# A change to a kernel

A Trainium2 kernel in raw Bass. Each change is traced through the code before it is run; then its result is given, and at the end why.

## The inputs

From the reference program:

~~~python
D_MODEL = 1024
BATCH = 1
SEQ = 256
DEPTH = 1
HEAD_DIM = 64
BLOCK = 128
DIL_PATTERNS = ((128, 1), (512, 4), (2048, 16))
N_DIL_GROUPS = 3
DIL_HEADS_PER_GROUP = 8
DIL_HEADS = N_DIL_GROUPS * DIL_HEADS_PER_GROUP
DIL_WIDTH = DIL_HEADS * HEAD_DIM
DIL_MERGED = DIL_HEADS_PER_GROUP * HEAD_DIM
SWA_WINDOW = 128
SWA_Q_HEADS = 16
SWA_KV_HEADS = 2
SWA_Q_WIDTH = SWA_Q_HEADS * HEAD_DIM
SWA_KV_WIDTH = SWA_KV_HEADS * HEAD_DIM
IN_WIDTHS = (DIL_WIDTH, DIL_WIDTH, DIL_WIDTH, SWA_Q_WIDTH, SWA_KV_WIDTH, SWA_KV_WIDTH, D_MODEL, D_MODEL)
IN_WIDTH = sum(IN_WIDTHS)
MOE_GROUPS = 4
EXPERTS_PER_GROUP = 8
N_EXPERTS = MOE_GROUPS * EXPERTS_PER_GROUP
TOP_K = 2
D_EXPERT = 512
RMS_EPS = 1e-6
DEPTH_2 = 2
N_EVEN = (DEPTH_2 + 1) // 2
N_ODD = DEPTH_2 // 2
POOL_DIM = D_MODEL // 2
POOL_WINDOWS = (2, 4, 8, 16)
N_POOL_GROUPS = len(POOL_WINDOWS)
POOL_GROUP_DIM = POOL_DIM // N_POOL_GROUPS
MLA_HEADS = 8
QK_NOPE_DIM = 64
QK_ROPE_DIM = 32
QK_DIM = QK_NOPE_DIM + QK_ROPE_DIM
def setup_inputs(seed=0):
    out = dict(first_inputs(seed))
    for name, value in second_inputs(seed + 1).items():
        if name != "x":
            out[name + "_2"] = value
    return out
def setup_inputs(seed=0):
    import zlib
    import numpy as np
    out = dict(_drawn_inputs(seed))
    spreads = {}
    factors = {'b_group': 5.099,
     'b_router': 3.162,
     'ev_norm_2': 4.15,
     'ev_pool_scale_2': 4.615,
     'ev_q_norm_2': 8.0,
     'ev_kv_norm_2': 8.0,
     'od_norm_2': 6.097,
     'od_b_rgate_2': 8.0,
     'od_b_igate_2': 8.0,
     'xa_norm_x_2': 8.0,
     'xa_norm_mem_2': 8.0,
     'ffn_norm_2': 3.079,
     'final_norm_2': 2.782}
    for name, (base, spread) in spreads.items():
        noise = np.random.default_rng([zlib.crc32(name.encode()), seed]).standard_normal(out[name].shape)
        drawn = base * np.exp(spread * noise) if base else spread * noise
        out[name] = __import__('jax').numpy.asarray(drawn.astype(out[name].dtype))
    for name, factor in factors.items():
        out[name] = (out[name] * factor).astype(out[name].dtype)
    return out
~~~

## The kernel

This version passes the check below. Parts that the changes do not touch are left out, as marked.

~~~python
from contextlib import ExitStack
from itertools import product
import numpy as np
import concourse.bass as bass
from concourse import mybir
F32 = mybir.dt.float32
F32R = mybir.dt.float32r
I32 = mybir.dt.int32
ALU = mybir.AluOpType
ACT = mybir.ActivationFunctionType
AX = mybir.AxisListType
P = 128
T = 256
D = 1024
DC = D // P
HD = 64
GROUPS = ((128, 1), (512, 4), (2048, 16))
DIL_HEADS = 8
SWA_HEADS = 16
SWA_WINDOW = 128
# ... lines 21 to 27 stand in the diff
PASSES = TILES + TWICE
FEW = (PAIRS_OUT - 1) // (SLOTS // 2)
def passes(m):
    return (2 * m, 2 * m + 1) if m < TWICE else (m + TWICE,)
D_FF = 2816
MLA_H, NOPE, ROPE, QK = 8, 64, 32, 96
XA_H, XA_HD = 4, 256
EPS = 1e-6
# ... lines 36 to 41 stand in the diff
_at = 0
for _n, _c in (("g_mix", 8), ("g_ffn", 8), ("g_final", 8), ("ev_norm", 8), ("pool_scale", 4), ("q_norm", 2),
               ("kv_norm", 1), ("od_norm", 8), ("conv_w", 32), ("conv_b", 8), ("b_r", 8), ("b_i", 8), ("lam", 8),
# ... lines 45 to 48 left out
def shape_constants():
# ... lines 50 to 53 left out
    for window, dil in GROUPS:
        ok = (back >= 0) & (back <= (window // dil) * dil) & (back % dil == 0)
        pats.append(np.where(ok, back, 1e30))
    pats.append(np.where((back >= 0) & (back <= SWA_WINDOW - 1), back, 1e30))
# ... lines 58 to 81 left out
def build(nc, t, out):
    with ExitStack() as ctx:
        def sb(name, shape, dt=F32):
            return ctx.enter_context(nc.sbuf_tensor(name, shape, dt))
        def sem(name):
            return ctx.enter_context(nc.semaphore(name))
        arena_at = -(-nc.sbuf_base // 32) * 32
        arena = sb("arena", [P, 62 * T])
        def over(name, at, shape, dt):
            return nc.alloc_sbuf_tensor_at(name, shape, dt, offset=arena_at + 4 * at)
        raw = [sb(f"raw{i}", [P, UNIT]) for i in range(RAW)]
        whi = [sb(f"whi{i}", [P, UNIT], F32R) for i in range(HL)]
        wlo = [sb(f"wlo{i}", [P, UNIT], F32R) for i in range(HL)]
# ... lines 95 to 102 left out
        rows = sb("rows", [P, SWA_HEADS + N_GRP + N_EXP])
# ... lines 104 to 106 left out
        ps = ctx.enter_context(nc.psum_tensor("ps", [P, 8, 512], F32))
# ... lines 108 to 118 left out
        def area(at, *shape):
            n = int(np.prod(shape))
            v = arena[:, at:at + n]
            if len(shape) == 2:
                v = v.rearrange("p (a b) -> p a b", a=shape[0])
            elif len(shape) == 3:
                v = v.rearrange("p (a b c) -> p a b c", a=shape[0], b=shape[1])
            return v
# ... lines 127 to 134 left out
        route = area(50 * T, PAIRS_OUT + P + N_EXP + 1)
        row_no, before = route[:, 0:PAIRS_OUT], route[:, PAIRS_OUT:PAIRS_OUT + P]
        exp_no = route[:, PAIRS_OUT + P:PAIRS_OUT + P + N_EXP]
        place = route[0:N_EXP, PAIRS_OUT + P + N_EXP:]
# ... lines 139 to 152 left out
        table_i = area(58 * T + 720, PASSES + N_EXP).bitcast(I32)
        start_i, order_i = table_i[:, 0:PASSES], table_i[:, PASSES:]
# ... lines 155 to 162 stand in the diff
        got_h = [xh[:, 4 * b:4 * b + 4, :].rearrange("p a t -> p (a t)").rearrange("p (k s) -> p k s", k=DC)
                 for b in range(2)]
        got_l = [xl[:, 4 * b:4 * b + 4, :].rearrange("p a t -> p (a t)").rearrange("p (k s) -> p k s", k=DC)
# ... lines 166 to 176 left out
        xb = over("xb", 33 * T, [P, DC, 2, T], F32R)
# ... lines 178 to 182 left out
        early_h = over("early_h", 16 * T, [P, DC, T], F32R)
        early_l = over("early_l", 24 * T, [P, DC, T], F32R)
# ... lines 185 to 187 left out
        put = c2[:, T + QK:T + 3 * QK].rearrange("p (a b) -> p a b", a=2)
        freq = c2[:, T + 3 * QK:T + 3 * QK + 2]
# ... lines 190 to 203 stand in the diff
        dve_step = sem("dve_step")
        silu_done, hid_ready, ah_ready, al_ready = (sem("silu_done"), sem("hid_ready"),
                                                                sem("ah_ready"), sem("al_ready"))
        att_scored, att_biased, att_max, att_exp, att_probs = (sem("att_scored"), sem("att_biased"), sem("att_max"),
                                                               sem("att_exp"), sem("att_probs"))
        third_scored = sem("third_scored")
        att_turned, att_pt, att_mixed, att_out = sem("att_turned"), sem("att_pt"), sem("att_mixed"), sem("att_out")
        def sems(names):
            return [sem(n) for n in names.split()]
# ... lines 213 to 217 left out
        rows_chosen, gath_mm, gath_h, gath_l, tails_set, starts_there, win_h, win_l = sems(
            "rows_chosen gath_mm gath_h gath_l tails_set starts_there win_h win_l")
        store_go = sem("store_go")
        r_silu, r_hid, r_hid_mm, r_hid_h, r_hid_l, r_y, y_stored, y_scaled, y_summed, y_turned = sems(
            "r_silu r_hid r_hid_mm r_hid_h r_hid_l r_y y_stored y_scaled y_summed y_turned")
        y_landed = [sem(f"y_landed{a}") for a in range(4)]
        x_summed, sums_there = sem("x_summed"), sem("sums_there")
# ... lines 225 to 236 left out
        pool_step = sem("pool_step")
        mem_again = sem("mem_again")
        lam_abs, lam_exp, lam_scale, lru_half, lru_r, lru_i, lru_x, lru_a, lru_kept, lru_t, lru_t_max, lru_root = sems(
            "lam_abs lam_exp lam_scale lru_half lru_r lru_i lru_x lru_a lru_kept lru_t lru_t_max lru_root")
        left_out, right_out = sem("left_out"), sem("right_out")
        gain_landed, ident_there = sem("gain_landed"), sem("ident_there")
        fin_squared, fin_mean, fin_root, fin_col, fin_gained = sems("fin_squared fin_mean fin_root fin_col fin_gained")
        units = []
        def kview(w):
            return w.rearrange("(k p) n -> p k n", p=P)
        def cut(w, kc, step, n=None):
# ... lines 248 to 272 left out
        moe = len(units)
# ... lines 274 to 295 left out
        units.append((kview(t["ev_w_q_up_2"][0]), 2, 768))
        memory_weights(5)
        u_kvup = len(units)
        units.append((kview(t["ev_w_kv_up_2"][0]), 1, 1024))
        memory_weights(6)
        u_pool = len(units)
        units.append((t["ev_pool_w_2"][0].rearrange("g p n -> p g n"), 4, P))
# ... lines 303 to 308 left out
        for w in ("od_w_rgate_2", "od_w_igate_2"):
            units.append((t[w][0].rearrange("h (k p) n -> p (h k) n", p=P), DC, 256))
        u_kv.append([u_early])
        for a in range(1, 8):
            u_kv[1].append(len(units))
            units.append((kv_second[:, :, a * 256:a * 256 + 256], DC, 256))
        u_odo = cut(t["od_w_out_2"][0], DC, 256)
# ... lines 316 to 321 stand in the diff
            return units[u][1] * units[u][2] if units[u] else UNIT
        def score_bank(step, g):
            if step["kind"] == "dil":
# ... lines 325 to 327 left out
                elif g == 2:
                    bank, at = 1, step["head"] * T
            else:
                bank, at = g, step["qt"] * T if step["kind"] == "swa" else 0
# ... lines 332 to 339 stand in the diff
            if kind == "dil":
                sl = slopes(24)
                for pair, qt, head in product(range(DIL_HEADS // 2), range(2), range(2)):
# ... lines 343 to 345 left out
                        for g in range(3):
                            c = 4 * g + hh // 2
                            sc.append([(qd[lo:lo + HD, c, qt * P:qt * P + P], kd[lo:lo + HD, c, 0:nk])])
                            bi.append((g, float(sl[8 * g + hh]) * 8.0))
                            for kt in range(qt + 1):
                                pv.append((vd[:, kt, (8 * g + hh) * HD:(8 * g + hh + 1) * HD], g, kt))
                        steps.append(dict(nk=nk, qt=qt, scores=sc, bias=bi, merged=True, sink=None, scale=0.125,
                                          kind=kind, head=head, pv=[(lo, 0, pv)], last=hh % 2 == 1 and qt == 1,
                                          y=[qd[:, hh // 2, :]]))
            elif kind == "swa":
# ... lines 356 to 411 left out
        S = [scr[:, b * 768:(b + 1) * 768].rearrange("p (g k) -> p g k", g=3) for b in range(3)]
# ... lines 413 to 419 left out
        lc_h, lc_l = over("lc_h", 41 * T, [P, 4, T], F32R), over("lc_l", 45 * T, [P, 4, T], F32R)
        og_h, og_l = over("og_h", 54 * T, [P, DC, T], F32R), over("og_l", 25 * T, [P, DC, T], F32R)
# ... lines 422 to 427 left out
        @block.sync
        def _(sp):
# ... lines 430 to 448 stand in the diff
                with sp.Fori(0, (n - 1) // 2) as i:
                    load(p0 + 2, g(i, 1), i=i)
# ... lines 451 to 465 left out
            def expert(j, i=None):
                at = order_i[0:1, j:j + 1] if i is None else order_i[0:1, bass.ds(i * LOOP + j, 1)]
                return sp.value_load(at, min_val=0, max_val=N_EXP - 1)
            def load_experts(p0):
                sp.wait_ge(starts_there, 1)
# ... lines 471 to 505 left out
            while u < len(units):
# ... lines 507 to 513 left out
                else:
                    if u == u_ev[0]:
                        sp.wait_ge(y_stored, 16 * PASSES)
                    elif u == u_ev[1]:
                        for a in range(4):
                            sp.wait_ge(y_landed[a], 16)
                    load(u, units[u][0])
                    u += 1
                if u == RAW:
                    sp.dma_start(c1[:], t["const1"]).then_inc(consts_landed, 16)
                    sp.dma_start(rows[:, 0:16], t["sinks"].partition_broadcast(P)).then_inc(consts_landed, 16)
                    sp.dma_start(rows[:, 16:52], t["b_route"].partition_broadcast(P)).then_inc(consts_landed, 16)
            for tt in range(2):
                for half, done in ((0, left_out), (1, right_out)):
                    sp.wait_ge(done, tt + 1)
                    sp.dma_start(out[tt * P:tt * P + P, 512 * half:512 * half + 512],
                                 y_fin[:, tt, half, :]).then_inc(out_landed, 16)
            sp.wait_ge(out_landed, 64)
        @block.tensor
        def _(pe):
            st = dict(lin=0, sq=0, step=0, xl=0, y=0, fresh=False, third=0)
            def high_in(u, i=None, step=6):
                pe.wait_ge(hi_ready, (0 if i is None else i * step) + u + 1)
            def low_in(u, i=None, step=6):
                pe.wait_ge(lo_ready, (0 if i is None else i * step) + u + 1)
# ... lines 539 to 574 left out
            def feature_unit(u, hsrc=None, lsrc=None, half=None, bank=None):
                hsrc, lsrc = hsrc or xh, lsrc or xl
                _, kc, n = units[u]
# ... lines 578 to 597 left out
            def fourth_unit(u, part):
                _, kc, n = units[u]
# ... lines 600 to 609 left out
            def token_unit(u, part=None, parts=1):
                _, kc, n = units[u]
# ... lines 612 to 653 left out
            def opening(o, u, h, l, both=False, bank=5):
                kc, n = (units[u][1], units[u][2]) if units[u] else (DC, T)
# ... lines 656 to 788 left out
            def gated(p0, n, trio):
# ... lines 790 to 830 left out
                def x_by_rows():
                    pe.wait_ge(ident_there, 1)
                    split_in()
                    for tt in range(2):
                        for c in range(DC):
                            o = ps[:, 2 * tt + c // 4, (c % 4) * P:(c % 4) * P + P]
                            rows = slice(tt * P, tt * P + P)
# ... lines 838 to 888 left out
                    down(p0 + 3 * at + 1, at - 1, trio + at)
                    at += 1
# ... lines 891 to 904 stand in the diff
                    wh, wl = wview(whi, u, 4, 512), wview(wlo, u, 4, 512)
                    four = slice(4 * part, 4 * part + 4)
# ... lines 907 to 913 stand in the diff
                            pe.wait_ge(win_h, add + s - 1)
                            pe.wait_ge(win_l, add + s - 1)
                            if m < HEAVY:
                                pe.wait_ge(r_silu, s - 1)
                        h, l = rows[s]
                        o = ps[:, s % 2 + 2 * up, :]
                        for k in range(4):
                            nc.tensor.matmul(o, h[:, k, :], wh[:, k, :], start=part == 0 and k == 0, stop=False)
                            if m < HEAVY:
                                nc.tensor.matmul(o, l[:, k, :], wh[:, k, :], start=False, stop=False)
                    low_in(u, i, 6 * LOOP)
                    for s in passes(m):
                        for k in range(4):
                            mm = nc.tensor.matmul(ps[:, s % 2 + 2 * up, :], rows[s][0][:, k, :], wl[:, k, :], start=False,
# ... lines 928 to 933 left out
                def turn_hidden(m, i=None):
                    add = 0 if i is None else i * LOOP
                    first = passes(m)[0]
                    if m >= HEAVY:
                        pe.wait_ge(pair_out, add + m - HEAVY + 1)
# ... lines 939 to 955 left out
                def down(half, u, m, i=None):
# ... lines 957 to 969 left out
                    if half == 0:
                        pe.wait_ge(r_hid_l if m < HEAVY else r_hid_h, add + last + 1)
# ... lines 972 to 995 left out
                for c in range(4):
                    gather(c, False)
                pe.wait_ge(xl_ready, st["xl"])
                for c in range(4):
                    gather(c, True)
# ... lines 1001 to 1014 stand in the diff
                    tile(m)
                with pe.Fori(0, (TILES - HEAVY - 3) // LOOP) as i:
                    for m in range(HEAVY + 1, HEAVY + 1 + LOOP):
                        tile(m, i)
                for m in range(HEAVY + 1 + (TILES - HEAVY - 3) // LOOP * LOOP, TILES):
                    tile(m)
                turn_hidden(TILES - 1)
                down(0, p0 + 6 * TILES - 2, TILES - 1)
                down(1, p0 + 6 * TILES - 1, TILES - 1)
            o = lin_bank()
            wh, wl = wview(whi, 0, DC, 256), wview(wlo, 0, DC, 256)
# ... lines 1026 to 1286 left out
            def evo_unit(u):
                wh, wl = wview(whi, u, DC, 256), wview(wlo, u, DC, 256)
                to = lin_bank()
                blocks = [[(wh[:, k, b * P:b * P + P], wl[:, k, b * P:b * P + P], *evo_in(k)) for k in range(DC)]
                          for b in range(2)]
                high_first([to[:, b, :] for b in range(2)], blocks, u).then_inc(unit_used, 1)
# ... lines 1293 to 1415 left out
            for a in range(2):
                u = u_rg + a
                weights_in(u)
                wh, wl = wview(whi, u, DC, 256), wview(wlo, u, DC, 256)
# ... lines 1420 to 1438 left out
            gated(ffn[1][0], ffn[1][1], trio0[1])
        @block.scalar
# ... lines 1441 to 1452 stand in the diff
                    st["hi"] += 1
            def split_high(src, dst, used=None):
# ... lines 1455 to 1459 left out
                nc.scalar.activation(dst, src, ACT.Copy).then_inc(xh_ready, 1)
# ... lines 1461 to 1466 left out
            def high_pair(a, gain, high):
                for c in (2 * a, 2 * a + 1):
                    last = nc.scalar.activation(high[:, c, :], x[:, c, :], ACT.Copy, scale=vcol(gain, c))
# ... lines 1470 to 1534 left out
            def copy_turned(s, step, PT):
# ... lines 1536 to 1542 left out
                if n > 4:
                    last = nc.scalar.activation(PT[s % 2][:, 4:n, :],
                                                ps[:, 3, 0:(n - 4) * P].rearrange("p (b q) -> p b q", q=P), ACT.Copy)
# ... lines 1546 to 1556 left out
            def attend_two(PT, weights, fill_out):
# ... lines 1558 to 1564 left out
                    copy_turned(s + 1, steps_a[s + 1], PT)
                    if s:
                        fill_out(s // 2 - 1)
# ... lines 1568 to 1581 stand in the diff
                    nc.scalar.activation(sil[s % 2], ps[:, s % 2, :], ACT.Silu).then_inc(r_silu, 1)
                def gate_out(u, s, i=None):
                    act.wait_ge(unit_used, (0 if i is None else i * (6 * LOOP)) + u)
                    nc.scalar.activation(sil[s % 2], ps[:, s % 2, :], ACT.Copy)
                def up_out(u, s, i=None):
                    act.wait_ge(unit_used, (0 if i is None else i * (6 * LOOP)) + u)
                    nc.scalar.activation(hid[s % 2], ps[:, 2 + s % 2, :], ACT.Copy).then_inc(pair_out, 1)
# ... lines 1589 to 1591 left out
                def y_there(u, m, i=None):
                    act.wait_ge(unit_used, (0 if i is None else i * (6 * LOOP)) + u)
                    first, w = passes(m)[0], P if m < HEAVY else SLOTS
                    for s in passes(m):
# ... lines 1596 to 1598 left out
                        nc.scalar.activation(y_out[s % 2][0:w, :], ps[0:w, at:at + 2, :].rearrange("p b n -> p (b n)"),
                                             ACT.Copy).then_inc(r_y, 1)
                def hidden_high(m, i=None):
                    add, first = 0 if i is None else i * LOOP, passes(m)[0]
                    if m >= HEAVY:
                        act.wait_ge(r_hid, add + first + 1)
                        nc.scalar.activation(hid_h[first % 2][:, :, 0:SLOTS],
                                             hid[first % 2][:, 0:256].rearrange("p (k s) -> p k s", k=4),
                                             ACT.Copy).then_inc(r_hid_h, 1)
                        return
                    for s in passes(m):
                        act.wait_ge(r_hid_mm, add + s + 1)
                        nc.scalar.activation(hid_h[s % 2], ps[:, 6 + s - first, :].rearrange("p (k s) -> p k s", k=4),
                                             ACT.Copy).then_inc(r_hid_h, 1)
                def tile_twice(m):
                    u = p0 + 6 * m - 2
                    ahead = passes(m + 1)
                    row = [row_start(s) for s in ahead]
# ... lines 1617 to 1631 left out
                def tile(m, i=None):
# ... lines 1633 to 1636 left out
                    if more:
                        row = row_start(s + 1, i)
# ... lines 1639 to 1643 left out
                    if m > HEAVY:
# ... lines 1645 to 1661 left out
                hi(p0)
                for c in range(4, DC):
# ... lines 1664 to 1671 stand in the diff
                hi(p0 + 3)
                hi(p0 + 4)
# ... lines 1674 to 1676 left out
                for m in range(1, HEAVY + 2):
                    tile(m)
                with act.Fori(0, (TILES - HEAVY - 4) // LOOP) as i:
                    for m in range(HEAVY + 2, HEAVY + 2 + LOOP):
                        tile(m, i)
                for m in range(HEAVY + 2 + (TILES - HEAVY - 4) // LOOP * LOOP, TILES):
                    tile(m)
                u = p0 + 6 * TILES
                def mem_high(a):
                    for c in (2 * a, 2 * a + 1):
                        last = nc.scalar.activation(xh[:, c, :], mem_first[:, c, :], ACT.Copy, scale=vcol("xa_m0", c))
                    last.then_inc(xh_ready, 1)
                    st["split"] += 1
                y_there(u - 2, TILES - 2)
# ... lines 1691 to 1704 left out
            def y_scale(tt):
                act.wait_ge(y_landed[2 * tt], 16)
                first = y_back[:, 2 * tt, :]
                nc.scalar.activation(first, first, ACT.Copy, scale=gates[:, tt, 0:1]).then_inc(y_scaled, 1)
            def gated(p0, n, trio):
# ... lines 1710 to 1712 left out
                def high(j, ready, used=None, i=None):
# ... lines 1714 to 1716 left out
                    nc.scalar.activation(ah[:, 2 * (j % 2):2 * (j % 2) + 2, :],
                                         hid[j % 2].rearrange("p (c t) -> p c t", c=2), ACT.Copy).then_inc(ah_ready, 1)
# ... lines 1719 to 1727 left out
                if trio:
                    act.wait_ge(unit_used, p0)
                    nc.scalar.activation(xh[:], x[:], ACT.Copy).then_inc(xh_ready, 1)
# ... lines 1731 to 1753 left out
            nc.scalar.activation(sm[:, 2, 23:24], ones[:, 0:1], ACT.Sqrt)
            act.wait_ge(vec_landed, 16)
# ... lines 1756 to 1762 stand in the diff
            for b in range(4):
                nc.scalar.activation(hbuf[:, 2 * b:2 * b + 2, :], x[:, 2 * b:2 * b + 2, :],
# ... lines 1765 to 1770 left out
            def tokens_out(n):
# ... lines 1772 to 1775 left out
                for tt in range(2):
                    last = nc.scalar.activation(vd[:, tt, (n - 12) * 256:(n - 11) * 256],
                                                ps[:, 6 + m % 2, tt * T:(tt + 1) * T], ACT.Copy, scale=rcol[:, tt:tt + 1])
# ... lines 1779 to 1843 left out
            nc.scalar.activation(k_early, ps[:, 4, :].rearrange("p (c t) -> p c t", c=2),
                                 ACT.Copy).then_inc(kswap_or_early_there, 1)
# ... lines 1846 to 1905 left out
            nc.scalar.activation(mq[0:QK, :, :], ps[0:QK, 0:4, :].rearrange("p b (c t) -> p (b c) t", c=2),
                                 ACT.Copy).then_inc(mq_there, 1)
# ... lines 1908 to 1910 left out
            nc.scalar.activation(mk[0:NOPE, :, :], ps[0:NOPE, 0:4, :].rearrange("p b (c t) -> p (b c) t", c=2),
                                 ACT.Copy).then_inc(mk_there, 1)
            act.wait_ge(pooled_there, 1)
            act.wait_ge(unit_used, u_kvup + 1)
            nc.scalar.activation(mv, ps[:, 4:6, :], ACT.Copy).then_inc(kv_out, 1)
# ... lines 1916 to 1934 left out
            def high_m(c):
                st["split"] += 1
                act.wait_ge(att_mixed, base + 2 * c + 2)
                nc.scalar.activation(ah[:, c, :], ps[:, 4 + c % 2, 0:T], ACT.Copy).then_inc(xh_ready, 1)
# ... lines 1939 to 1946 left out
            nc.scalar.activation(xh[:, 0:4, :], ypool, ACT.Copy).then_inc(xh_ready, 1)
# ... lines 1948 to 1959 left out
            def cross(l):
# ... lines 1961 to 1968 left out
                def out_high(h):
                    act.wait_ge(att_mixed, base + 2 * h + 2)
                    nc.scalar.activation(xh[:, 2 * h:2 * h + 2, :], ps[:, 4 + h % 2, :].rearrange("p (c t) -> p c t", c=2),
                                         ACT.Copy).then_inc(xh_ready, 1)
# ... lines 1973 to 2063 left out
            def fin_right(tt):
                act.wait_ge(fin_col, tt + 1)
                act.wait_ge(fin_gained, 2 * tt + 2)
                nc.scalar.activation(y_fin[:, tt, 1, :], y_fin[:, tt, 1, :], ACT.Copy,
# ... lines 2068 to 2077 left out
        def _(dve):
            st = dict(lo=0, lin=0, step=0, split=0, norm=0, chain=0, y=0, sums=0, top=moe)
# ... lines 2080 to 2083 left out
                dve.wait_ge(dve_step, st["chain"])
            def lo(u, i=None, step=6):
                dve.wait_ge(hi_ready, (0 if i is None else i * step) + (u + 1))
# ... lines 2087 to 2093 stand in the diff
                    lo(st["lo"])
                    st["lo"] += 1
            def split_low(src, high, low, used=None):
# ... lines 2097 to 2100 left out
                v.tensor_tensor(low, src, high.bitcast(F32), ALU.subtract).then_inc(xl_ready, 1)
            def low_pair(a, gain, high, low):
                st["split"] += 1
                dve.wait_ge(xh_ready, st["split"])
                for c in (2 * a, 2 * a + 1):
                    last = v.scalar_tensor_tensor(out=low[:, c, :], in0=x[:, c, :], scalar=vcol(gain, c),
                                                  in1=high[:, c, :].bitcast(F32), op0=ALU.mult, op1=ALU.subtract)
                last.then_inc(xl_ready, 1)
            def split_lows(src, used=None, high=None, low=None):
                for k in range(0, DC, 2):
                    split_low(src[:, k:k + 2, :], (high or xh)[:, k:k + 2, :], (low or xl)[:, k:k + 2, :], used)
# ... lines 2112 to 2117 left out
            def norm(src, c, width, gain, dst=None, squared=False, done=None, at=0, bank=5, between=None,
# ... lines 2119 to 2125 left out
                to = hbuf if dst is None else dst
                high, low = parts or (xh, xl)
# ... lines 2128 to 2138 left out
            def root(width, to, bank=5, col=0):
# ... lines 2140 to 2142 left out
                v.reciprocal(to, to).then_inc(ms_ready, 1)
# ... lines 2144 to 2287 left out
            def attend_two(y_of, between):
# ... lines 2289 to 2304 left out
                out(n - 1)
                dve.wait_ge(att_out, st["y"])
# ... lines 2307 to 2322 stand in the diff
                def hidden_turned(s, i=None):
                    dve.wait_ge(r_silu, (0 if i is None else i * LOOP) + s + 1)
                    v.tensor_tensor(hid[s % 2][:, 0:256], ps[:, 6, 256:512], sil[s % 2][:, 0:256],
                                    ALU.mult).then_inc(r_hid, 1)
                def hidden_low(m, i=None):
                    add, first = 0 if i is None else i * LOOP, passes(m)[0]
                    if m >= HEAVY:
                        dve.wait_ge(r_hid_h, add + first + 1)
                        v.tensor_tensor(hid_l[first % 2][:, :, 0:SLOTS],
                                        hid[first % 2][:, 0:256].rearrange("p (k s) -> p k s", k=4),
                                        hid_h[first % 2][:, :, 0:SLOTS].bitcast(F32), ALU.subtract).then_inc(r_hid_l, 1)
                        return
                    for s in passes(m):
                        dve.wait_ge(r_hid_h, add + s + 1)
                        v.tensor_tensor(hid_l[s % 2], ps[:, 6 + s - first, :].rearrange("p (k s) -> p k s", k=4),
                                        hid_h[s % 2].bitcast(F32), ALU.subtract).then_inc(r_hid_l, 1)
                def tile_twice(m):
                    u = p0 + 6 * m - 2
                    ahead = passes(m + 1)
                    row = [row_start(s) for s in ahead]
# ... lines 2343 to 2348 left out
                    window(ahead[0], m + 1, row[0])
# ... lines 2350 to 2352 left out
                    for s, r in zip(ahead[1:], row[1:]):
                        window(s, m + 1, r)
                    lo(u + 6)
                    lo(u + 7)
                def tile(m, i=None):
# ... lines 2358 to 2360 left out
                    more = m < TILES - 1
                    if more:
                        row = row_start(s + 1, i)
                    lo(u + 2, i, 6 * LOOP)
                    if m > HEAVY:
                        hidden_turned(s - 1, i)
                    lo(u + 3, i, 6 * LOOP)
                    lo(u + 4, i, 6 * LOOP)
# ... lines 2369 to 2375 stand in the diff
                    lo(u + 6, i, 6 * LOOP)
                    if more:
# ... lines 2378 to 2380 left out
                lo(p0)
                lo(p0 + 1)
# ... lines 2383 to 2390 stand in the diff
                lo(p0 + 4)
                dve.wait_ge(first_done, 1)
# ... lines 2393 to 2396 left out
                for m in range(1, HEAVY + 2):
                    tile(m)
                with dve.Fori(0, (TILES - HEAVY - 4) // LOOP) as i:
                    for m in range(HEAVY + 2, HEAVY + 2 + LOOP):
                        tile(m, i)
                for m in range(HEAVY + 2 + (TILES - HEAVY - 4) // LOOP * LOOP, TILES):
                    tile(m)
                u = p0 + 6 * TILES
                def mem_low(a):
                    st["split"] += 1
                    dve.wait_ge(xh_ready, st["split"])
                    for c in (2 * a, 2 * a + 1):
                        last = v.scalar_tensor_tensor(out=xl[:, c, :], in0=mem_first[:, c, :], scalar=vcol("xa_m0", c),
                                                      in1=xh[:, c, :].bitcast(F32), op0=ALU.mult, op1=ALU.subtract)
# ... lines 2411 to 2430 left out
            def softplus():
                lam = vec[:, VECS["lam"][0]:VECS["lam"][0] + 8]
                row = lambda k: lsm[:, k, :]
                link(v.tensor_scalar(row(5), lam, -1.0, None, ALU.mult))
                v.tensor_tensor(row(0), row(5), lam, ALU.max).then_inc(lam_abs, 1)
# ... lines 2436 to 2448 left out
                v.tensor_scalar(row(7), row(4), LRU_C / 2, None, ALU.mult).then_inc(lam_scale, 1)
# ... lines 2450 to 2452 left out
            def gated(p0, n, trio, gain=None):
# ... lines 2454 to 2482 left out
                def low(j, g, used=None, i=None):
# ... lines 2484 to 2486 left out
                    v.tensor_tensor(al[:, 2 * (j % 2):2 * (j % 2) + 2, :],
                                    hid[j % 2].rearrange("p (c t) -> p c t", c=2),
                                    ah[:, 2 * (j % 2):2 * (j % 2) + 2, :].bitcast(F32),
                                    ALU.subtract).then_inc(al_ready, 1)
# ... lines 2491 to 2531 left out
            for q in range(4):
# ... lines 2533 to 2535 left out
                else:
                    dve.wait_ge(hi_ready, 1)
                cols = slice(512 * q, 512 * q + 512)
                v.tensor_tensor(wlo[0][:, cols], raw[0][:, cols], whi[0][:, cols].bitcast(F32),
                                ALU.subtract).then_inc(first_or_early_lo if q < 3 else lo_ready, 1)
# ... lines 2541 to 2668 left out
            v.tensor_tensor(col(4, 4), gl, wide(0, 4), ALU.subtract).then_inc(route_grp, 1)
# ... lines 2670 to 2680 left out
            v.tensor_tensor(col(23), col(22), col(20), ALU.subtract).then_inc(route_two, 1)
# ... lines 2682 to 2702 left out
            row = table_f[0:1, :]
# ... lines 2704 to 2709 left out
            v.tensor_copy(table_i[0:1, :], row).then_inc(starts_there, 1)
            v.tensor_tensor(both, ident[:, 0:SLOTS], ident[:, SLOTS:], ALU.add).then_inc(both_set, 1)
# ... lines 2712 to 2735 left out
            def fold(to, done):
                link(v.tensor_tensor(to[:, 0:4, :], to[:, 0:4, :], to[:, 4:8, :], ALU.add))
                link(v.tensor_tensor(to[:, 0:2, :], to[:, 0:2, :], to[:, 2:4, :], ALU.add))
                v.tensor_tensor(to[:, 0, :], to[:, 0, :], to[:, 1, :], ALU.add).then_inc(done, 1)
# ... lines 2740 to 2848 left out
            def low_m(c):
                st["split"] += 1
                dve.wait_ge(xh_ready, st["split"])
                v.tensor_tensor(al[:, c, :], ps[:, 4 + c % 2, 0:T], ah[:, c, :].bitcast(F32),
                                ALU.subtract).then_inc(xl_ready, 1)
# ... lines 2854 to 2870 left out
            def cross(l):
# ... lines 2872 to 2881 left out
                def out_low(h):
# ... lines 2883 to 2885 left out
                    v.tensor_tensor(xl[:, two, :], ps[:, 4 + h % 2, :].rearrange("p (c t) -> p c t", c=2),
                                    xh[:, two, :].bitcast(F32), ALU.subtract).then_inc(xl_ready, 1)
# ... lines 2888 to 3005 left out
        def _(pool):
# ... lines 3007 to 3015 left out
                pool.wait_ge(pool_step, st["step"])
            g = nc.gpsimd
# ... lines 3018 to 3025 stand in the diff
                return min(P, PAIRS_OUT // (m + 1) - part * P)
            def store(s, n):
                row = row_start(s)
# ... lines 3029 to 3033 left out
                pool.dma_start(compact[bass.ds(row, n), :], y_out[s % 2][0:n, :]).then_inc(y_stored, 16)
            pool.wait_ge(starts_there, 1)
            for m in range(TILES):
# ... lines 3037 to 3043 stand in the diff
            for tt in range(2):
                for k in range(2):
                    pool.indirect_dma_start(y_back[:, 2 * tt + k, :], None, compact[0:PAIRS_OUT, :],
                                            bass.IndirectOffsetOnAxis(rows_i[:, tt, k:k + 1], 0)).then_inc(y_landed[2 * tt + k], 16)
# ... lines 3048 to 3058 left out
            for dst, quarter in ((a1, 0.0), (a0, 0.25)):
                link(g.tensor_scalar(n, dst, float(1 / (2 * np.pi)), quarter, ALU.mult, ALU.add))
                link(g.tensor_scalar(n, n, magic, None, ALU.add))
                link(g.tensor_scalar(n, n, magic, None, ALU.subtract))
# ... lines 3063 to 3126 left out
~~~

## The check

Each version is built for the chip and then run in the instruction-level simulator with its race detector on. The run must end, and the outputs must be finite and agree with the reference within bounds. A version can fail by a data race, a semaphore race, a deadlock, NaN or inf, wrong values, a read of memory that it has not written, or a refusal by the build. The simulator fills memory that was never written with NaN and refuses most reads of bytes that still belong to an earlier tile.

## Change 1, to the kernel above

~~~diff
--- before.py
+++ after.py
@@ -21,7 +21,7 @@
 N_EXP, N_GRP, D_EXP = 32, 4, 512
 TILES = N_EXP
 PAIRS_OUT = 2 * T
-LOOP = 2
+LOOP = 4
 SLOTS = 64
 TWICE = (PAIRS_OUT - 1) // P
 HEAVY = (PAIRS_OUT - 1) // SLOTS
@@ -36,6 +36,7 @@
 LRU_C = 8.0
 FAR = -1e30
 RAW = 6
+DEEP = 8
 HL = 3
 UNIT = 2048
 VECS = {}
@@ -155,8 +156,10 @@
         both = area(58 * T + 960, SLOTS)
         zeros = area(60 * T + 320, P)
         WIDE = PAIRS_OUT + P
-        xc_h = over("xc_h", 0, [P, DC, WIDE], F32R)
-        xc_l = over("xc_l", 20 * T, [P, DC, WIDE], F32R)
+        xc = over("xc", 0, [P, DC, WIDE], F32)
+        first_h = over("first_h", 20 * T, [P, DC, 2 * P], F32R)
+        first_l = over("first_l", 28 * T, [P, DC, 2 * P], F32R)
+        raw += [area((20 + 8 * b) * T, UNIT) for b in range(DEEP - RAW)]
         chosen_rows = over("chosen_rows", 44 * T, [P, 2, PAIRS_OUT], F32R)
         y_out = [area(40 * T, D), area(54 * T, D)]
         y_back = area(24 * T, 4, D)
@@ -190,14 +193,14 @@
         icnt = c2[:, T + 3 * QK + 2:].rearrange("p (g t) -> p g t", g=4)
         posf = area(53 * T, T)
         mem_rstd = area(52 * T, T)
-        raw_landed = [sem(f"raw_landed{i}") for i in range(RAW)]
+        first_or_deep_landed = [sem(f"first_or_deep_landed{q}") for q in range(4)]
+        raw_landed = [sem(f"raw_landed{i}") for i in range(RAW)] + first_or_deep_landed[0:DEEP - RAW]
         hi_ready, lo_ready, unit_used = sem("hi_ready"), sem("lo_ready"), sem("unit_used")
         lin_evac = [sem("lin_evac0"), sem("lin_evac1")]
         x_landed = [sem(f"x_landed{b}") for b in range(4)]
         consts_landed, second_landed = sem("consts_landed"), sem("second_landed")
         vec_landed, out_landed, x_again = sem("vec_landed"), sem("out_landed"), sem("x_again")
         ones_set, first_squared = sem("ones_set"), sem("first_squared")
-        first_landed = [sem(f"first_landed{q}") for q in range(4)]
         first_or_early_hi, first_or_early_lo = sem("first_or_early_hi"), sem("first_or_early_lo")
         sq_ready, ss_ready, ms_ready, rstd_ready = sem("sq_ready"), sem("ss_ready"), sem("ms_ready"), sem("rstd_ready")
         h_ready, xh_ready, xl_ready = sem("h_ready"), sem("xh_ready"), sem("xl_ready")
@@ -316,6 +319,16 @@
         u_xa.append(second_attention(1))
         ffn.append(gated_ffn(1))
         trio0 = [0, ffn[0][1]]
+        deep_from, deep_to = moe + 12, moe + 6 * TILES
+        slot, landings, taken_by = [], [], []
+        uses, last_user = [0] * RAW + [1] * (DEEP - RAW), [None] * DEEP
+        for u in range(len(units)):
+            a = (u - deep_from) % DEEP if deep_from <= u < deep_to else None
+            slot.append(u % RAW if a is None else (deep_from + a) % RAW if a < RAW else a)
+            taken_by.append(last_user[slot[u]])
+            last_user[slot[u]] = u
+            uses[slot[u]] += u > 0
+            landings.append(16 * uses[slot[u]])
         def wview(buf, u, kc, n):
             return buf[u % HL][:, 0:kc * n].rearrange("p (k n) -> p k n", k=kc)
         def usize(u):
@@ -332,8 +345,8 @@
                 if step["kind"] in ("xa", "mla"):
                     bank, at = step["qt"], g * step["nk"]
             return ps[:, bank, at:at + step["nk"]]
-        def gather_bank(c, low):
-            return c if low else 4 + c % 4
+        def gather_bank(c):
+            return 4 + c if c < 4 else 2 + (c - 4)
         compact = nc.dram_tensor("compact_y", (WIDE, D), F32, kind="Internal").ap()
         def attention(kind, l=0):
             steps = []
@@ -430,19 +443,21 @@
             sp.dma_start(vec[:, 0:NV], t["vecs"]).then_inc(vec_landed, 16)
             def load(u, src, i=None, step=6):
                 if i is not None:
-                    sp.wait_ge(lo_ready, i * step + (u - RAW + 1))
+                    sp.wait_ge(lo_ready, i * step + taken_by[u] + 1)
+                elif taken_by[u] is not None:
+                    sp.wait_ge(lo_ready, taken_by[u] + 1)
                 elif u >= RAW:
-                    sp.wait_ge(lo_ready, u - RAW + 1)
+                    sp.wait_ge(lo_ready, deep_from)
                 kc, n = src.shape[1], src.shape[2]
                 if i is None and u == 0:
                     for q in range(4):
                         sp.dma_start(x[:, 2 * q:2 * q + 2, :],
                                      kview(t["xT"])[:, 2 * q:2 * q + 2, :]).then_inc(x_landed[q], 16)
                         sp.dma_start(raw[0][:, 512 * q:512 * q + 512].rearrange("p (k n) -> p k n", k=2),
-                                     src[:, 2 * q:2 * q + 2, :]).then_inc(first_landed[q], 16)
+                                     src[:, 2 * q:2 * q + 2, :]).then_inc(first_or_deep_landed[q], 16)
                     return
-                sp.dma_start(raw[u % RAW][:, 0:kc * n].rearrange("p (k n) -> p k n", k=kc),
-                             src).then_inc(raw_landed[u % RAW], 16)
+                sp.dma_start(raw[slot[u]][:, 0:kc * n].rearrange("p (k n) -> p k n", k=kc),
+                             src).then_inc(raw_landed[slot[u]], 16)
             def load_gated(p0, n, g, uu, d):
                 load(p0, g(0, 0))
                 load(p0 + 1, uu(0, 0))
@@ -891,14 +906,16 @@
                 down(p0 + 3 * n - 1, n - 1, trio + n, last=True)
             def experts(p0):
                 def gather(c, low):
-                    o = ps[:, gather_bank(c, low), :]
-                    if c >= 4 and not low:
-                        pe.wait_ge(gath_h, c - 3)
+                    o = ps[:, gather_bank(c), :]
+                    if c >= 6 and not low:
+                        pe.wait_ge(gath_h, (2, 3)[c - 6])
+                        pe.wait_ge(gath_l, (1, 3)[c - 6])
                     src = tok_l if low else tok_h
                     for tt in range(2):
-                        mm = nc.tensor.matmul(o, src[:, tt, c * P:c * P + P], chosen_rows[:, tt, :], start=tt == 0,
-                                              stop=tt == 1)
-                    mm.then_inc(gath_mm, 1)
+                        mm = nc.tensor.matmul(o, src[:, tt, c * P:c * P + P], chosen_rows[:, tt, :],
+                                              start=tt == 0 and not low, stop=tt == 1 and low)
+                    if low:
+                        mm.then_inc(gath_mm, 1)
                 def unit(u, m, up, part, i=None):
                     add = 0 if i is None else i * LOOP
                     high_in(u, i, 6 * LOOP)
@@ -907,7 +924,7 @@
                     rows = {}
                     for s in passes(m):
                         if m == 0:
-                            rows[s] = xc_h[:, :, s * P:s * P + P][:, four, :], xc_l[:, :, s * P:s * P + P][:, four, :]
+                            rows[s] = first_h[:, four, s * P:s * P + P], first_l[:, four, s * P:s * P + P]
                         else:
                             rows[s] = got_h[s % 2][:, four, :], got_l[s % 2][:, four, :]
                         if m and not up and not part:
@@ -1001,14 +1018,14 @@
                 pe.wait_ge(starts_there, 1)
                 for c in range(4, 8):
                     gather(c, False)
-                pe.wait_ge(gath_l, 4)
+                    gather(c, True)
+                pe.wait_ge(gath_l, 6)
                 pe.wait_ge(both_set, 1)
                 unit(p0, 0, 0, 0)
-                pe.wait_ge(gath_h, 8)
-                for c in range(4, 8):
-                    gather(c, True)
+                pe.wait_ge(gath_h, 9)
+                pe.wait_ge(gath_l, 9)
                 unit(p0 + 1, 0, 1, 0)
-                pe.wait_ge(gath_l, 8)
+                pe.wait_ge(gath_l, 12)
                 unit(p0 + 2, 0, 0, 1)
                 unit(p0 + 3, 0, 1, 1)
                 for m in range(1, HEAVY + 1):
@@ -1441,12 +1458,12 @@
         def _(act):
             st = dict(hi=0, lin=0, step=0, split=0, want=0, norm=0, sums=0, top=moe)
             def hi(u, i=None, step=6):
-                act.wait_ge(raw_landed[u % RAW],
-                            (0 if i is None else i * (step // 6 * 16)) + 16 * (u // RAW + (u % RAW > 0)))
+                act.wait_ge(raw_landed[slot[u]],
+                            (0 if i is None else i * (16 * step // (RAW if step == 6 else DEEP))) + landings[u])
                 if i is not None or u >= HL:
                     act.wait_ge(unit_used, (0 if i is None else i * step) + (u - HL + 1))
                 n = usize(u)
-                nc.scalar.activation(whi[u % HL][:, 0:n], raw[u % RAW][:, 0:n], ACT.Copy).then_inc(hi_ready, 1)
+                nc.scalar.activation(whi[u % HL][:, 0:n], raw[slot[u]][:, 0:n], ACT.Copy).then_inc(hi_ready, 1)
             def ahead(u):
                 while st["hi"] < min(u + HL, st["top"]):
                     hi(st["hi"])
@@ -1568,14 +1585,16 @@
                 st["step"] += n
             def experts(p0):
                 def gathered(c):
-                    act.wait_ge(gath_mm, c + 1 if c < 4 else c + 5)
-                    nc.scalar.activation(xc_h[:, c, 0:PAIRS_OUT], ps[:, gather_bank(c, False), :], ACT.Copy).then_inc(gath_h, 1)
+                    act.wait_ge(gath_mm, c + 1)
+                    nc.scalar.activation(first_h[:, c, :], ps[:, gather_bank(c), 0:2 * P], ACT.Copy).then_inc(gath_h, 1)
+                    if c % 2 == 0:
+                        nc.scalar.activation(xc[:, c, 0:PAIRS_OUT], ps[:, gather_bank(c), :], ACT.Copy).then_inc(gath_h, 1)
                 def row_start(m, i=None):
                     at = start_i[0:1, m:m + 1] if i is None else start_i[0:1, bass.ds(i * LOOP + m, 1)]
                     return act.value_load(at, min_val=0, max_val=PAIRS_OUT)
                 def window(s, m, row):
                     w = P if m < HEAVY else SLOTS
-                    nc.scalar.activation(got_h[s % 2][:, :, 0:w], xc_h[:, :, bass.ds(row, w)],
+                    nc.scalar.activation(got_h[s % 2][:, :, 0:w], xc[:, :, bass.ds(row, w)],
                                          ACT.Copy).then_inc(win_h, 1)
                 def silu(u, s):
                     act.wait_ge(unit_used, u)
@@ -1664,8 +1683,9 @@
                     gathered(c)
                 hi(p0 + 1)
                 hi(p0 + 2)
-                act.wait_ge(gath_h, 8)
-                act.wait_ge(tails_set, 2)
+                act.wait_ge(gath_h, 12)
+                act.wait_ge(gath_l, 12)
+                act.wait_ge(tails_set, 1)
                 act.wait_ge(starts_there, 1)
                 for s in passes(1):
                     window(s, 1, row_start(s))
@@ -1756,7 +1776,7 @@
             for q in range(4):
                 act.wait_ge(x_landed[q], 16)
                 high_pair(q, "g_mix", xh)
-                act.wait_ge(first_landed[q], 16)
+                act.wait_ge(first_or_deep_landed[q], 16)
                 nc.scalar.activation(whi[0][:, 512 * q:512 * q + 512], raw[0][:, 512 * q:512 * q + 512],
                                      ACT.Copy).then_inc(first_or_early_hi if q < 3 else hi_ready, 1)
             st["split"] += 4
@@ -2087,7 +2107,7 @@
                 if i is not None or u >= HL:
                     dve.wait_ge(unit_used, (0 if i is None else i * step) + (u - HL + 1))
                 n = usize(u)
-                v.tensor_tensor(wlo[u % HL][:, 0:n], raw[u % RAW][:, 0:n], whi[u % HL][:, 0:n].bitcast(F32),
+                v.tensor_tensor(wlo[u % HL][:, 0:n], raw[slot[u]][:, 0:n], whi[u % HL][:, 0:n].bitcast(F32),
                                 ALU.subtract).then_inc(lo_ready, 1)
             def ahead(u):
                 while st["lo"] < min(u + HL, st["top"]):
@@ -2307,16 +2327,20 @@
                 st["step"] += n
             def experts(p0):
                 def gathered(c):
-                    dve.wait_ge(gath_mm, c + 5 if c < 4 else c + 9)
-                    v.tensor_copy(xc_l[:, c, 0:PAIRS_OUT], ps[:, gather_bank(c, True), :]).then_inc(gath_l, 1)
+                    dve.wait_ge(gath_h, c + 1 + (c + 1) // 2)
+                    v.tensor_tensor(first_l[:, c, :], ps[:, gather_bank(c), 0:2 * P], first_h[:, c, :].bitcast(F32),
+                                    ALU.subtract).then_inc(gath_l, 1)
+                    if c % 2 == 1:
+                        v.tensor_copy(xc[:, c, 0:PAIRS_OUT], ps[:, gather_bank(c), :]).then_inc(gath_l, 1)
                 def row_start(m, i=None):
                     at = start_i[0:1, m:m + 1] if i is None else start_i[0:1, bass.ds(i * LOOP + m, 1)]
                     return dve.value_load(at, min_val=0, max_val=PAIRS_OUT)
-                def window(s, m, row):
-                    if m < HEAVY:
-                        v.tensor_copy(got_l[s % 2], xc_l[:, :, bass.ds(row, P)]).then_inc(win_l, 1)
-                    else:
-                        v.tensor_copy(got_h[s % 2][:, :, SLOTS:], xc_l[:, :, bass.ds(row, SLOTS)]).then_inc(win_l, 1)
+                def window(s, m, row, i=None):
+                    w = P if m < HEAVY else SLOTS
+                    dve.wait_ge(win_h, (0 if i is None else i * LOOP) + s - 1)
+                    to = got_l[s % 2] if m < HEAVY else got_h[s % 2][:, :, SLOTS:]
+                    v.tensor_tensor(to, xc[:, :, bass.ds(row, w)], got_h[s % 2][:, :, 0:w].bitcast(F32),
+                                    ALU.subtract).then_inc(win_l, 1)
                 def hidden(s):
                     dve.wait_ge(r_silu, s + 1)
                     v.tensor_tensor(hid[s % 2], ps[:, 2 + s % 2, :], sil[s % 2], ALU.mult).then_inc(r_hid, 1)
@@ -2369,7 +2393,7 @@
                     hidden_low(m - 1, i)
                     lo(u + 5, i, 6 * LOOP)
                     if more:
-                        window(s + 1, m + 1, row)
+                        window(s + 1, m + 1, row, i)
                     if m < HEAVY:
                         dve.wait_ge(unit_used, u + 4)
                         hidden(s)
@@ -2383,8 +2407,9 @@
                 for c in range(4, DC):
                     gathered(c)
                 lo(p0 + 2)
-                dve.wait_ge(gath_l, 8)
-                dve.wait_ge(tails_set, 2)
+                dve.wait_ge(gath_l, 12)
+                dve.wait_ge(gath_h, 12)
+                dve.wait_ge(tails_set, 1)
                 for s in passes(1):
                     window(s, 1, row_start(s))
                 lo(p0 + 3)
@@ -3018,8 +3043,7 @@
             pool.wait_ge(gath_mm, 2)
             link(g.memset(zeros, 0.0))
             wide_zeros = zeros.unsqueeze(1).broadcast_to([P, DC, P])
-            g.tensor_copy(xc_h[:, :, PAIRS_OUT:], wide_zeros).then_inc(tails_set, 1)
-            g.tensor_copy(xc_l[:, :, PAIRS_OUT:], wide_zeros).then_inc(tails_set, 1)
+            g.tensor_copy(xc[:, :, PAIRS_OUT:], wide_zeros).then_inc(tails_set, 1)
             def row_start(s):
                 return pool.value_load(start_i[0:1, s:s + 1], min_val=0, max_val=PAIRS_OUT)
             def rows_of(m, part):
@@ -3037,7 +3061,7 @@
                 for part, s in enumerate(passes(m)):
                     store(s, rows_of(m, part))
                 if m == TWICE:
-                    pool.wait_ge(gath_mm, 16)
+                    pool.wait_ge(gath_mm, 8)
                     pool.dma_start(mem_first, kview(t["memT"])).then_inc(mem_landed, 16)
                     pool.dma_start(posf.bitcast(I32), t["positions_2"].partition_broadcast(P)).then_inc(second_landed, 16)
             pool.wait_ge(y_stored, 16 * PASSES)
~~~

### Trace

1. Hunks in order.
- `LOOP` 2 to 4; `DEEP = 8`.
- `xc_h`/`xc_l` become one F32 `xc` (0 to 20T), plus F32R `first_h` (20T to 28T) and `first_l` (28T to 36T). `raw[6]` is at 20T to 28T and `raw[7]` at 28T to 36T.
- `first_landed` is renamed; two of these semaphores serve as `raw_landed[6:8]`.
- New tables `slot`, `landings`, `taken_by`, with `deep_from = moe+12`, `deep_to = moe+192`.
- `gather_bank(c)` gives banks 4,5,6,7,2,3,4,5.
- SP `load` waits by `taken_by`.
- PE `gather` accumulates high and low in one bank, with 8 `gath_mm` increments and new waits.
- ACT `hi`, `gathered` and `window`, and DVE `lo`, `gathered` and `window`, are rewritten.
- Pool writes one tail copy and waits `gath_mm` 8.

2. Constants. `TWICE` = 511//128 = 3, `HEAVY` = 7, `TILES` = 32, `PASSES` = 35. The PE loop runs (32-7-3)//4 = 5 trips over tiles 8 to 27, with tail 28 to 31. The ACT and DVE loops run 21//4 = 5 trips over tiles 9 to 28, with tail 29 to 31. A trip covers 24 units, a multiple of `HL` = 3, `RAW` = 6 and `DEEP` = 8, so static buffer indices repeat. Parity `s % 2` also repeats with step 4.

3. Landings. Each deep slot is used 24/8 = 3 times a trip, and `16 * step // DEEP` = 16·24/8 = 48 matches. For `step == 6` the term is 16, as before. The first loop unit on ACT is near p0+54, beyond `deep_from+8`, and the last near p0+6·28+5 = p0+173, below p0+192. Slots 6 and 7 start at `uses` = 1, which accounts for the 16 from unit 0's quarter loads on `first_or_deep_landed[0]` and `[1]`. Slot 0 skips u = 0 through `u > 0`, equal to the old formula. The range of SP's expert loop lies in lines 471 to 505, which are left out.

4. Slot reuse. At `deep_from`, a = 0 gives slot `deep_from % 6`, continuing the old ring. `taken_by` is the true last user, also after `deep_to`, and DVE's `lo` of that unit follows `hi_ready`, so both readers are done. A load can run 8 ahead and waits only on earlier units, so no cycle forms there.

5. Do `raw[6]` and `raw[7]` overwrite `first_h`/`first_l` while PE reads them? Their first units are moe+18 and moe+19, with `taken_by` None, so SP waits `lo_ready >= deep_from` = moe+12, meaning `lo(moe+11)` is done. That `lo` waits `unit_used >= moe+9`. Tile 0's readers are units p0 to p0+3, done at `unit_used` = p0+4, taking p0 = moe from `deep_to`. The chain closes the overlap. For `y_back` at 24T to 40T, Pool waits `y_stored, 16 * PASSES`, which follows the last down units and so their `hi` and `lo`.

6. Counts of `gath_h`. ACT increments twice for even c and once for odd c.
- c=0: 1 (`first_h`), 2 (`xc`)
- c=1: 3
- c=2: 4, 5
- c=3: 6
- c=4: 7, 8
- c=5: 9
- c=6: 10, 11
- c=7: 12

DVE's `gath_l` runs c0: 1; c1: 2, 3; c2: 4; c3: 5, 6; c4: 7; c5: 8, 9; c6: 10; c7: 11, 12.

7. DVE's wait `c + 1 + (c + 1) // 2` gives 1, 3, 4, 6, 7, 9, 10, 12 for c = 0 to 7. For odd c this is ACT's last access of the bank. For even c the value (1, 4, 7, 10) is only the `first_h` copy; the `xc` copy raises the count to 2, 5, 8, 11.

8. Can ACT and DVE be in one bank together? Take c = 0, bank 4. ACT issues the `first_h` copy from `ps[:, 4, 0:256]` (count 1), then at once, with no wait, `nc.scalar.activation(xc[:, c, 0:PAIRS_OUT], ps[:, gather_bank(c), :], ...)`, which reads all of bank 4 on 128 partitions. DVE passes `gath_h >= 1` and issues `tensor_tensor(first_l[:, c, :], ps[:, gather_bank(c), 0:2 * P], ...)` on bank 4. No semaphore lies between them in either direction. The Trainium skill, "PSUM — Partial Sum Buffer", states that two engines on one bank and quadrant collide, a ScalarE read with a VectorE read included, with an error status and mostly wrong read data. In the passing code the old `gather_bank` gave ACT banks 4 to 7 and DVE bank c for c below 4, and elsewhere, as in `low_m`, DVE reads the bank only after ACT's sole read. The unordered pair recurs at c = 2 (bank 6), c = 4 (bank 2) and c = 6 (bank 4). This is a PSUM bank conflict.

9. Bank reuse by PE. c = 6 writes bank 4 after `gath_h >= 2`, `gath_l >= 1`, all readers of c = 0. c = 7 writes bank 5 after 3 and 3, all readers of c = 1. `unit(p0+1, up=1)` writes banks 2 and 3 after `gath_h >= 9`, `gath_l >= 9`, covering c = 4 and 5. Earlier users of banks 2 and 3 before c = 4 lie in left-out lines.

10. Accumulation. Order is high c0 to c3, then low c0 to c3, in banks 4 to 7. Each bank gets `start` once, at high tt = 0, and nothing else starts there in the printed lines. The increment sits on the last low matmul, in order c = 0 to 7, so ACT's `c + 1` is exact and Pool's 8 is the final count.

11. Tile 0 operands. `unit(p0, part 0)` reads `first_h[:, 0:4]` and `first_l[:, 0:4]` after `gath_l >= 6`; each `first_l` write followed its `first_h` write. Part 1 waits `gath_l >= 12`. `passes(0)` = (0, 1) gives columns up to 256, the width of the tensors.

12. Tail of `xc`. Its first written word is 512. Pool now starts at `gath_mm >= 2`, after low c0 and c1 only, while gathers c2 to c7 still read `tok_h`, `tok_l` and `chosen_rows`. `chosen_rows` at 44T is clear. The placement of `tok_h`/`tok_l` and some of the earlier owners of 0 to 36T are in left-out lines.

13. Windows. The first ACT window is s = 2 and makes `win_h` = 1, so `s - 1` matches, and a loop trip adds 4. Both engines wait for 12, 12 and `tails_set` 1 before reading `xc`. The DVE subtract has two SBUF inputs starting at partition 0, and its output is F32R as in `split_low`. ACT's later overwrite of `got_h[s % 2]` depends on waits in left-out lines; PE's `win_l` wait precedes its use of that buffer. DVE's new wait on `win_h` could form a cycle only through those same lines.

14. Weighing. Counts, slots, landings and bank reuse close on printed lines, and semaphore numbers do not grow. The one fault shown is step 8: ACT's second read and DVE's read of bank 4 at c = 0 are unordered on every schedule, and they come at the start of the expert phase. The doubt is whether the detector reports two reads of one bank. The forecast is a PSUM bank conflict.

Verdict before the run: it fails with a data race (chance of passing: 36 in 100).

### Result

The version failed with a data race.

~~~text
PsumBankConflict: PSUM bank conflict (core 0): DVE READ(ps) and the earlier Activation READ(ps) both use PSUM bank 4, partitions 0-31, and nothing orders them: the earlier instruction is Activation instruction #251 and engine DVE is only synchronized with Activation instructions through #250.
Prior Instruction I-10469 : ACT Activation out=[dt.float32@xc_49_set:[[5120, 128], [1, 512]]] in=[dt.float32@ps_set+2048:[[4096, 128], [1, 512]], 0, 1, 0] func=ActivationFunctionType.Copy  update:S[gath_h]++1
Current Instruction I-13043 : DVE TensorTensor wait:S[gath_h]>=1 out=[dt.float32r@first_l_51_set:[[2048, 128], [1, 256]]] in=[dt.float32@ps_set+2048:[[4096, 128], [1, 256]], dt.float32@first_h_50_set:[[2048, 128], [1, 256]]] op=AluOpType.subtract  update:S[gath_l]++1
~~~

## Trying a fix

Step 8 found this: I-10469 is ACT's `xc` copy, instruction #251, and I-13043 is DVE's subtract, whose `gath_h` wait of 1 covers only #250. The repair must count ACT's last read of each bank: 2, 5, 8, 11 for even c, with odd c unchanged.

~~~diff
--- before.py
+++ after.py
@@ -2328,5 +2328,5 @@
             def experts(p0):
                 def gathered(c):
-                    dve.wait_ge(gath_h, c + 1 + (c + 1) // 2)
+                    dve.wait_ge(gath_h, c + 2 + c // 2)
                     v.tensor_tensor(first_l[:, c, :], ps[:, gather_bank(c), 0:2 * P], first_h[:, c, :].bitcast(F32),
                                     ALU.subtract).then_inc(gath_l, 1)
~~~

The wait becomes 2, 3, 5, 6, 8, 9, 11, 12, so each DVE read of a gather bank follows ACT's last read there, at c = 2, 4 and 6 too. ACT's `gathered` waits only on `gath_mm`, and PE's gathers 6 and 7 need only c = 0 and 1 from DVE, so no cycle appears. Totals stay 12. The remaining risk is a hidden fault in the deep slots or the windows, whose left-out waits are not visible; a pass is likelier. Chance of passing: 80 in 100.

The patched version passed the check.

The run confirms the wait: with `c + 2 + c // 2` the check passes, so the deep slots and the windows showed no fault in the simulator; the patched version was not run on a chip. The patch cures the fault. For even c it gives up the overlap of DVE's subtract with ACT's `xc` copy, the unsafe one; odd c and the rest of the change stand.

## Why change 1 failed

The deciding rule, from the message and the Trainium skill, "PSUM — Partial Sum Buffer": two engines may not use one bank and quadrant unordered, reads included. Before the change each engine read once per c; for c = 4 to 7, where both used one bank, PE's wait `gath_h, 8` and its low gather put ACT's read before DVE's.

On a chip (not run), overlapping reads would raise `PSUM_COLLISION` and mostly return wrong data, by that page.

The trace in hindsight. Step 8 decided it, on the counts of steps 6 and 7, and those hold. The result settles the doubt of step 14: the detector reports two reads of one bank. Steps 3, 9, 12 and 13 left points to left-out lines, step 5 took p0 = moe by inference, and step 6 took the order of ACT's and DVE's `gathered` calls for c0 to c3 from omitted lines. The patched version, which differs only in the DVE wait, passed, so these raise no fault in the simulator; for the chip they are not run. Step 14 said too much when it let landings and bank reuse close on printed lines, since steps 3 and 9 had left points of both to left-out lines. Step 10's words that each bank gets `start` once and that nothing else starts there hold only for the gathers of c = 0 to 3: banks 4 and 5 get `start` again at c = 6 and c = 7, after the waits of step 9, so no fault follows from it. The trace named no second fault, and the run showed none.

To carry over. When two of TensorE, ScalarE and VectorE use the same PSUM bank and quadrant, reads included, every pair of their accesses needs an order, in one direction or the other. Where a semaphore gives it, list the running count per instruction and check that the wait covers every access of the bank that is not itself held behind the waiting engine, not merely the copy whose data it needs.
